# A change to a kernel

A Trainium2 kernel in raw Bass. Each change is traced through the code before it is run; then its result is given, and at the end why.

## The inputs

From the reference program:

~~~python
D_MODEL = 1024
BATCH = 1
SEQ = 256
DEPTH = 2
DEC_BATCH = 8
DEC_SEQ = 4
PAST_LEN = 2048
PAGE_SIZE = 128
N_A_LAYERS = DEPTH // 2
N_B_LAYERS = DEPTH - N_A_LAYERS
N_DENSE = (DEPTH + 1) // 2
N_MOE = DEPTH // 2
CONV_WIDTH = 31
N_HEADS = 16
HEAD_DIM = 64
N_KV_HEADS = 4
GROUP = N_HEADS // N_KV_HEADS
BLOCK = 64
TOP_N = 16
WINDOW = 512
CMP_HIDDEN = 2 * HEAD_DIM
FORCE_SCORE = 1e4
Q_BLOCK = 32
N_BUCKETS = 32
MAX_EXACT = N_BUCKETS // 2
MAX_DISTANCE = 128
D_FF = 2816
N_EXPERTS = 8
TOP_K_EXPERTS = 2
D_FF_EXPERT = 2816
KV_SLOTS = 6
PAGED_SLOTS = 4
EPS = 1e-6
NEG = -1e30
TINY = 1e-30
kernel_name = "yoco_conformer_conv_nsa_decoder_step"
~~~

The reference program's inputs, by name, type and shape:

~~~text
x_prompt: float32 [1, 256, 1024]
x_sample: float32 [8, 4, 1024]
cache_kv: float32 [160, 128, 4, 4, 64]
state_win_kv: float32 [8, 512, 2, 4, 64]
state_conv: float32 [1, 8, 30, 1024]
page_table: int32 [8, 16]
norm_mix: float32 [2, 1024]
norm_ffn: float32 [2, 1024]
norm_kv: float32 [1024]
norm_final: float32 [1024]
conv_w_pw1: float32 [1, 1024, 2048]
conv_b_pw1: float32 [1, 2048]
conv_w_dw: float32 [1, 31, 1024]
conv_b_dw: float32 [1, 1024]
conv_ln_g: float32 [1, 1024]
conv_ln_b: float32 [1, 1024]
conv_w_pw2: float32 [1, 1024, 1024]
conv_b_pw2: float32 [1, 1024]
w_kv: float32 [1024, 1536]
cmp_pos: float32 [2, 64, 64]
cmp_w1: float32 [2, 4096, 128]
cmp_w2: float32 [2, 128, 64]
nsa_w_in: float32 [1, 1024, 1072]
nsa_w_out: float32 [1, 1024, 1024]
rel_bias: float32 [32, 16]
ffn_w_gate: float32 [1, 1024, 2816]
ffn_w_up: float32 [1, 1024, 2816]
ffn_w_down: float32 [1, 2816, 1024]
moe_w_router: float32 [1, 1024, 8]
moe_w_gate: float32 [1, 8, 1024, 2816]
moe_w_up: float32 [1, 8, 1024, 2816]
moe_w_down: float32 [1, 8, 2816, 1024]
~~~

## The kernel

This version passes the check below. Parts that the changes do not touch are left out, as marked.

~~~python
import math
from contextlib import ExitStack
import numpy as np
import concourse.bass as bass
from concourse import mybir
F32 = mybir.dt.float32
I32 = mybir.dt.int32
ALU = mybir.AluOpType
ACT = mybir.ActivationFunctionType
AXX = mybir.AxisListType.X
P = 128
D = 1024
# ... lines 13 to 19 left out
NH, HD, NKV, G = 16, 64, 4, 4
KVC = NKV * HD
# ... lines 22 to 24 left out
NFREE = NBLK - 2
NBK = 32
DFF, FC = 2816, 22
NE = 8
GC = 3 * NH
EPS, NEG, TINY, FORCE = 1e-6, -1e30, 1e-30, 1e4
PAIRS = NB // 2
RING = 5
# ... lines 33 to 40 stand in the diff
    nf = np.maximum(n, 1).astype(np.float32)
    large = 16 + (np.log(nf / 16) / math.log(128 / 16) * 16).astype(np.int32)
    return np.where(n < 16, n, np.minimum(large, NBK - 1))
def constants():
    c = {}
    c["ident"] = np.eye(P)
    c["flip"] = np.eye(P)[::-1]
    y = np.arange(TOE)
    oh = np.zeros((NBK + 1, TOE))
# ... lines 50 to 53 left out
    q = np.arange(TP)
    ohc = np.zeros((NBK, 2, 4, P))
    mc = np.zeros((P, 2, 4))
    for qt in range(2):
        for n in range(4):
            d = q[qt * P:(qt + 1) * P] - (n * BLOCK + BLOCK - 1)
            ohc[bucket(d), qt, n, np.arange(P)] = 1
# ... lines 61 to 63 left out
    r = np.arange(P)
    rb, rh, rt = r // 64, (r // 4) % 16, r % 4
    def onehot(pos):
        m = np.zeros((4, NBK, len(pos)))
        for t in range(4):
            m[t, bucket(PAST + t - pos), np.arange(len(pos))] += 1
            m[t, NBK - 1] -= 1
        return m.reshape(P, -1)
    c["oh_smp"] = np.concatenate([onehot(np.arange(PAST - WIN, PAST)),
                                  onehot(PAST + np.arange(TSN) % TS),
                                  onehot(np.arange(NBLK) * BLOCK + BLOCK - 1)], 1)
    c["last_bucket"] = (np.arange(P) % NBK == NBK - 1).astype(float)[:, None]
    c["own_token"] = (np.arange(P)[:, None] // NBK == np.arange(4)[None]).astype(float)
    kb, kt = np.arange(TSN) // TS, np.arange(TSN) % TS
    mn = np.zeros((P, PAIRS, TSN))
    sel = np.zeros((TSN, PAIRS, P))
    for pr in range(PAIRS):
        mn[:, pr] = np.where((kb[None] == 2 * pr + rb[:, None]) & (kt[None] <= rt[:, None]), 0, NEG)
# ... lines 82 to 84 left out
    c["mask_win"] = np.where(np.arange(4)[None] >= rt[:, None], 0, NEG)
    c["row_head"] = (rh[:, None] == np.arange(16)[None]).astype(float)
    c["row_half"] = (rh[:, None] // 4 % 2 == np.arange(2)[None]).astype(float)
    c["same_kv"] = ((r[:, None] // 16 == r[None] // 16) & (rt[:, None] == rt[None])).astype(float)
    i = np.arange(NFREE)
    c["earlier"] = np.broadcast_to((i[None] < i[:, None]).reshape(1, -1), (P, NFREE * NFREE))
# ... lines 91 to 96 stand in the diff
def build(nc, a, out):
    ctx = ExitStack()
    with ctx:
        sem_names = {}
        def sem(name):
            if name not in sem_names:
                sem_names[name] = ctx.enter_context(nc.semaphore(name))
            return sem_names[name]
        base0 = ctx.enter_context(nc.sbuf_tensor("arena", [P, ARENA // 4], F32))
        cursor = [0]
        def view(off, *shape, parts=P):
            n = int(np.prod(shape))
# ... lines 109 to 115 left out
        def take(*shape, parts=P):
            off = cursor[0]
            cursor[0] += int(np.prod(shape))
            return view(off, *shape, parts=parts)
# ... lines 120 to 194 left out
        edge = take(NFREE)
# ... lines 196 to 200 left out
        biasc = take(2, 4, NH)
        wr = take(KD, NE)
        before = take(P)
# ... lines 204 to 209 stand in the diff
        ohtoe = take(TOE, parts=NBK + 1)
        rel33 = take(NH, parts=NBK + 1)
        ohcp = take(8, P, parts=NBK)
# ... lines 213 to 278 left out
        Ye = take(D)
# ... lines 280 to 297 left out
        rkB = take(3, NE, NE)
        HT = He.rearrange("p a b -> p (a b)")
        key8 = take(NE)
        rank8 = take(NE)
        place = take(2, NE)
        cap8 = take(NE)
        room8 = take(NE)
        sort8 = take(NE, NE)
# ... lines 306 to 314 left out
        Hs = sqflat[:, 0:8 * P].rearrange("p (a c) -> p a c", a=2)
        es = sqflat[:, 8 * P:16 * P].rearrange("p (a c) -> p a c", a=2)
# ... lines 317 to 322 left out
        zero = view(top_l0, D)
# ... lines 324 to 326 left out
        ps = ctx.enter_context(nc.psum_tensor("ps", [P, 8, 512], F32))
        xg_dram = nc.dram_tensor("xg_scratch", [(3 * NE + 2) * P, D], F32, kind="Internal").ap()
        yg_dram = nc.dram_tensor("yg_scratch", [3 * NE * P, D], F32, kind="Internal").ap()
# ... lines 330 to 334 left out
        def cols(w, c0, slot, n=256):
# ... lines 336 to 340 left out
        for j in range(4):
            for half in range(2):
                plan.append(lambda s, c=half * D + j * 256: cols(a["conv_w_pw1"][0], c, s))
        for u in range(11):
            for w in ("ffn_w_gate", "ffn_w_up"):
                plan.append(lambda s, w=w, c=u * 256: cols(a[w][0], c, s))
        for k in range(11):
            plan.append(rows2(a["ffn_w_down"][0], k))
        for j in range(6):
            plan.append(lambda s, c=j * 256: cols(a["w_kv"], c, s))
        def win_slot(s, pr, gg):
            w = a["nsa_w_in"][0]
            v = s.rearrange("p (k g q d) -> p k g q d", k=KD, g=2, q=2)
            return [(v[:, :, g2, q, :], w[:, c0:c0 + HD].rearrange("(k p) n -> p k n", p=P))
                    for q in range(2) for g2 in range(2)
                    for c0 in [512 * pr + 256 * q + HD * (2 * gg + g2)]]
        for pr in range(2):
            for gg in range(2):
                plan.append(lambda s, pr=pr, gg=gg: win_slot(s, pr, gg))
        def wout_slot(s, c0):
            w = a["nsa_w_out"][0][:, c0:c0 + 256].rearrange("(p q g d) n -> p q d g n", p=2, q=2, g=4)
            v = s.rearrange("x (p g n) -> x p g n", p=2, g=4)
            return [(v[64 * q:64 * q + 64, pr], w[pr, q]) for pr in range(2) for q in range(2)]
        for j in range(4):
            plan.append(lambda s, c=j * 256: wout_slot(s, c))
        NPRE = len(plan)
        full = [sem(f"ring_full{s}") for s in range(RING)]
        counts, need = [0] * RING, []
        for g, f in enumerate(plan):
            s = g % RING
            counts[s] += 16 * len(f(ring[:, s, :]))
            need.append((s, counts[s]))
        mfull = [(full[s], counts[s]) for s in range(RING)] + [(sem(f"kv_in{u}"), (PAIRS - 1) * (64 if u < 8 else 32))
                                                              for u in range(0, 10, 2)] + [(sem("kv_first0"), 4 * 64 + 32)]
        M0 = -(-NPRE // RING) * RING
# ... lines 376 to 383 stand in the diff
            def __call__(self, ins):
                self.n += 1
# ... lines 386 to 405 left out
        def kv_unit(eng, page, pr, u):
# ... lines 407 to 412 left out
            elif pr == 1 and u < 5:
                eng.wait_ge(sem("prompt_done"), 1)
            elif pr == 1:
# ... lines 416 to 432 left out
        def _(sp):
            def weights(g0, g1):
                for g in range(g0, g1):
                    if g >= RING:
                        sp.wait_ge(slot_used, g - RING + 1)
# ... lines 438 to 443 left out
            sp.dma_start(pagesI, a["page_table"].rearrange("b n -> (b n)").unsqueeze(0)).then_inc(sem("pt_in"), 16)
# ... lines 445 to 453 left out
            sp.wait_ge(slot_used, 8)
# ... lines 455 to 469 left out
            sp.wait_ge(sem("y_put"), YZERO)
# ... lines 471 to 479 left out
            def expert_slot(e, turn, k):
                slot = mslots[k % MRING]
                if k < 22:
                    w = a["moe_w_up" if k % 2 else "moe_w_gate"][0]
                    c0 = (k // 2) * 256
# ... lines 485 to 491 left out
            def expert_slots(e, turn, k0=0):
                for k in range(k0, 33):
                    last = k - MRING
                    sp.wait_ge(slot_used, turn * EPAD + (M0 + (4 * (last // 4) + 4 if 0 <= last < 20 else last + 1)))
                    expert_slot(e, turn, k)
            def experts(j, turn):
                e = sp.value_load(orderI[0:1, bass.ds(j, 1)], min_val=0, max_val=NE - 1)
                expert_slots(bass.ds(e, 1), turn)
            sp.wait_ge(sem("o_ready"), PAIRS)
            for k in range(MRING):
                if k < RING:
                    sp.wait_ge(slot_used, M0 + k - RING + 1)
# ... lines 504 to 520 left out
        def _(gp):
# ... lines 522 to 552 left out
            nc.gpsimd.memset(zero, 0.0).then_inc(sem("zero_made"), 1)
            gp.wait_ge(sem("zero_made"), 1)
            for b in range(3 * NE + 2):
                gp.dma_start(xg_dram[b * P:(b + 1) * P, :], zero).then_inc(sem("xg_zero"), 16)
            gp.wait_ge(sem("xg_zero"), 26 * 16)
            gp.wait_ge(sem("y_put"), YZERO)
# ... lines 559 to 579 left out
        def _(act):
# ... lines 581 to 613 left out
            for u in range(4):
                act.wait_ge(slot_used, START["pw1"] + 2 * u + 2)
# ... lines 616 to 622 left out
            def hidden_out(b):
                act.wait_ge(sem("cmp_used"), b + 1)
                bk = 2 * (b % 2)
                sc.activation(hid, ps[:, bk:bk + 2, 0:P], ACT.Copy).then_inc(sem("hid_ev"), 1)
# ... lines 627 to 633 left out
            def blocks_out(b):
                act.wait_ge(sem("co_mm"), b + 1)
                sc.activation(kcT[:, :, b, :], ps[:, 5, 0:2 * NBLK].rearrange("p (a b) -> p a b", a=2), ACT.Copy)
                sc.activation(vc[:, b, :], ps[0:NBLK, 5, 256:256 + KVC], ACT.Copy).then_inc(sem("co_ev"), 1)
# ... lines 638 to 640 left out
            for j in range(4):
                q = slice(32 * j, 32 * j + 1)
                ins = sc.activation(pz[q], ps[q, 6:8, 0:P], ACT.Copy)
            ins.then_inc(sem("pz_ready"), 1)
            act.wait_ge(sem("pb_mm"), 1)
            sc.activation(pbias, ps[:, 5, 254:256], ACT.Copy).then_inc(sem("pb_ready"), 1)
# ... lines 647 to 649 left out
            for b in range(1, NB - 1):
                hidden_out(b)
                if b == NB - 2:
                    act.wait_ge(sem("ln_sum"), 1)
                    sc.activation(rstd, ps[:, 6, 0:T], ACT.Copy, scale=1.0 / D).then_inc(sem("ln_mean"), 1)
# ... lines 655 to 659 left out
            for c in range(KD):
                if c % (KD // 2) == 0:
                    act.wait_ge(sem("ln_hat"), 1 + c // (KD // 2))
                sc.activation(xnT[:, c, :], acc[:, c, :], ACT.Silu, scale=vec[:, LNG + c:LNG + c + 1],
# ... lines 664 to 667 left out
                   .then_inc(sem("w1p_in"), 16)
                act.dma_start(w2[:, kvi, :], a["cmp_w2"][kvi]).then_inc(sem("w1p_in"), 16)
            act.wait_ge(sem("pw2_mm"), 4)
# ... lines 671 to 677 stand in the diff
                act.dma_start(dst, a[name].rearrange("p (a b) -> p a b", a=dst.shape[1])).then_inc(sem("in_att"), 16)
            for t in range(4):
                act.dma_start(rel4[32 * t:32 * t + 32, :], a["rel_bias"]).then_inc(sem("in_att"), 16)
            act.dma_start(wgate, a["nsa_w_in"][0][:, D:D + GC].rearrange("(k p) n -> p k n", p=P))\
               .then_inc(sem("in_att"), 16)
            act.dma_start(wr, a["moe_w_router"][0].rearrange("(k p) n -> p k n", p=P)).then_inc(sem("in_att"), 16)
            norm(1)
            hidden_act(NB - 1)
            def tails_out(j):
                act.wait_ge(sem("convo_mm"), j + 1)
                n, bk = (30 if j == 0 else 120), (2, 6, 2)[j]
                sc.activation(convo[0:n, j, :], ps[0:n, bk:bk + 2, :].rearrange("p a b -> p (a b)"), ACT.Copy)\
# ... lines 690 to 694 left out
            for u in range(11):
                act.wait_ge(slot_used, START["ffn"] + 2 * u + 2)
                if u >= 2:
                    act.wait_ge(sem("ffn_ev"), u - 1)
                bk = 4 * (u % 2)
                sc.activation(e0[:, u % 2], ps[:, bk:bk + 2, 0:T], ACT.Silu).then_inc(sem("ffn_exp"), 1)
# ... lines 701 to 708 stand in the diff
            act.wait_ge(sem("toe_ev"), 1)
            act.dma_start(toe_dram, toe).then_inc(sem("toe_out"), 16)
            act.wait_ge(sem("toe_out"), 16)
# ... lines 712 to 714 left out
            for j in range(6):
                act.wait_ge(slot_used, START["kv"] + j + 1)
                bk = 4 * (j % 2)
                sc.activation(kv[:, 0:2, j * KVC:(j + 1) * KVC], ps[:, bk:bk + 2, 0:KVC], ACT.Copy)
                for r in range(4):
                    c0 = j * KVC + r * HD
                    ins = sc.activation(kv[0:TSN, 2, c0:c0 + HD], ps[32 * r:32 * r + 32, bk + 2, 0:HD], ACT.Copy)
# ... lines 722 to 732 left out
            for s in range(2):
                act.wait_ge(sem("kt_mm"), s + 1)
                sc.activation(KT[:, s], ps[:, 4 + 2 * s:6 + 2 * s, 0:T], ACT.Copy).then_inc(sem("kt_ev"), 1)
# ... lines 736 to 740 left out
            for j in range(4):
                act.wait_ge(slot_used, START["win"] + j + 1)
# ... lines 743 to 756 left out
            sc.activation(part, ps[:, 0, 0:P], ACT.Copy).then_inc(sem("pch_ready"), 1)
            act.wait_ge(sem("pcmp_used"), 2)
            sc.activation(chid, ps[:, 1, 0:16], ACT.Silu, bias=pbias[:, 0:1])
            sc.activation(chidV, ps[:, 1, 16:32].rearrange("p (k n) -> p k n", k=NKV).unsqueeze(2).to_broadcast([P, NKV, NH, 4]),
                          ACT.Silu, bias=pbias[:, 1:2]).then_inc(sem("pch_ready"), 1)
# ... lines 762 to 772 left out
            def pa_turned(i):
                w, nk = i % 2, P * (i % 2 + 1)
                act.wait_ge(sem("pa_tr"), i + 2)
                sc.activation(PTp[:, w].rearrange("p (q i) c -> p q (i c)", q=2)[:, :, 0:2 * nk],
                              ps[:, 4:6, 0:2 * nk], ACT.Copy).then_inc(sem("pa_pt"), 1)
# ... lines 778 to 784 left out
            sc.activation(PTc, ps[0:64, 6, 0:2 * P].rearrange("p (a b) -> p a b", a=2), ACT.Copy).then_inc(sem("pa_pt"), 1)
# ... lines 786 to 796 left out
            for pr in range(PAIRS):
# ... lines 798 to 816 left out
                sc.activation(PTn, ps[0:TSN, 4, 0:3 * P].rearrange("p (a b) -> p a b", a=3), ACT.Copy)\
# ... lines 818 to 820 left out
            for t, (t0, n) in enumerate(TILES):
                act.wait_ge(sem("xr_mm"), t + 1)
                bk = 2 * (t % 2)
                sc.activation(Xn[0:n, t, :], ps[0:n, bk:bk + 2, :].rearrange("p a b -> p (a b)"), ACT.Copy)\
# ... lines 825 to 829 left out
            for t, (t0, n) in enumerate(TILES):
                act.wait_ge(sem("hn_mm"), t + 1)
                bk = 2 * (t % 2)
                sc.activation(hN[0:n, t, :], ps[0:n, bk:bk + 2, :].rearrange("p a b -> p (a b)"), ACT.Copy)\
                  .then_inc(sem("hn_ev"), 1)
            def rows_in(n):
                act.wait_ge(sem("xt_mm"), n)
                sc.activation(XeT, ps[:, 0:2, :].rearrange("p a (b c) -> p (a b) c", c=P), ACT.Copy).then_inc(sem("xe_ev"), 1)
            def next_rows(n):
                act.dma_start(XeN, xg_dram[bass.ds(n * P, P), :] if not isinstance(n, int) else xg_dram[n * P:(n + 1) * P, :])\
# ... lines 840 to 844 left out
            def experts(turn):
                for u in range(11):
                    v = turn * 11 + u
                    act.wait_ge(slot_used, turn * EPAD + (M0 + 2 * u + 2))
                    act.wait_ge(sem("gu_ev"), v + 1)
                    sc.activation(ee[:, u % 2], ps[:, 2 + u % 2, 0:2 * P], ACT.Silu).then_inc(sem("gu_exp"), 1)
# ... lines 851 to 899 stand in the diff
                act.wait_ge(sem("summed"), t + 1)
                sc.activation(Gs[0:n, t, 0, :], hN[0:n, t, :], ACT.Square, accum_out=ssq[0:n, t:t + 1])\
# ... lines 902 to 908 left out
        def _(dve):
# ... lines 910 to 977 left out
            every = rstd.unsqueeze(1).to_broadcast([P, KD // 2, T])
# ... lines 979 to 994 left out
            for u in range(11):
                dve.wait_ge(sem("ffn_exp"), u + 1)
                e, bk = e0[:, u % 2], 4 * (u % 2)
                v.tensor_tensor(Hf[:, 2 * u:2 * u + 2, :], e, ps[:, bk + 2:bk + 4, 0:T], ALU.mult)\
                 .then_inc(sem("ffn_ev"), 1)
            dve.wait_ge(slot_used, START["down"] + 11)
            link(v.tensor_tensor(hT, hT, ps[:, :, 0:T], ALU.add))
            dve.wait_ge(sem("in_att"), 25 * 16)
            v.memset(rel33[NBK:NBK + 1, :], NEG)
            v.tensor_tensor(RB.rearrange("p (b h t) -> p b h t", b=2, h=NH),
                            rel4.unsqueeze(1).unsqueeze(3).to_broadcast([P, 2, NH, 4]),
                            ownt.unsqueeze(1).unsqueeze(1).to_broadcast([P, 2, NH, 4]), ALU.mult)\
             .then_inc(sem("rb_ready"), 1)
# ... lines 1008 to 1013 left out
            for kvi in range(2):
                c0 = 80 * kvi
                first, second = (ident[:, c:c + 16].rearrange("p (b k) -> p k b", k=NKV) for c in (c0, c0 + 32))
                ins = v.tensor_tensor(fold[:, kvi, :].rearrange("p (k b) -> p k b", k=NKV), first, second, ALU.add)
# ... lines 1018 to 1022 left out
            link(v.tensor_tensor(biasc, ps[:, 4, 0:8 * NH].rearrange("p (a b c) -> p a b c", a=2, b=4),
                                 mneg.unsqueeze(3).to_broadcast([P, 2, 4, NH]), ALU.add))
# ... lines 1025 to 1034 left out
            for pr in range(PAIRS):
                dve.wait_ge(sem("gs_mm"), PAIRS)
                tmp = small[:, 16:64].rearrange("p (h b) -> p h b", h=NH)
                link(v.tensor_tensor(tmp, ps[:, 6, pr * GC:(pr + 1) * GC].rearrange("p (h b) -> p h b", h=NH),
                                     rowh.unsqueeze(2).to_broadcast([P, NH, 3]), ALU.mult))
# ... lines 1040 to 1049 left out
            def blocks_in():
# ... lines 1051 to 1054 left out
                v.tensor_tensor(Pc, Pc, mc.unsqueeze(3).to_broadcast([P, 2, NH, 4]), ALU.subtract)                 .then_inc(sem("pa_max"), 1)
            def blocks_out():
# ... lines 1057 to 1062 left out
                v.tensor_tensor(Pc, Pc, cs.unsqueeze(3).to_broadcast([P, 2, NH, 4]), ALU.mult).then_inc(sem("pa_p"), 1)
# ... lines 1064 to 1068 left out
            def back(i):
# ... lines 1070 to 1077 left out
                v.tensor_tensor(Sp[:, w, :, :, 0:nk], Sp[:, w, :, :, 0:nk],
                                each.unsqueeze(3).to_broadcast([P, 2, 2, nk]), ALU.mult).then_inc(sem("pa_p"), 1)
# ... lines 1080 to 1098 left out
            def blocks(pr):
# ... lines 1100 to 1102 left out
                v.tensor_reduce(sm[:, 0:1], x, AXX, ALU.max, negate=True).then_inc(sem("sc_max"), 1)
# ... lines 1104 to 1121 left out
            for pr in range(PAIRS):
# ... lines 1123 to 1145 left out
                v.tensor_reduce(sm[:, 4:5], smx[:, 5:7], AXX, ALU.max, negate=True).then_inc(sem("s_max"), 1)
# ... lines 1147 to 1172 left out
            for j in range(4):
                dve.wait_ge(slot_used, START["wout"] + j + 1)
# ... lines 1175 to 1184 left out
            v.tensor_reduce(m8[:, :, 0:1], lg, AXX, ALU.max, negate=True).then_inc(sem("rt_max"), 1)
            si, sj = lg.unsqueeze(3).to_broadcast([P, 3, NE, NE]), lg.unsqueeze(2).to_broadcast([P, 3, NE, NE])
            link(v.tensor_tensor(rkB, sj, si, ALU.is_equal))
            for t in range(3):
                ins = v.tensor_tensor(rkB[:, t], rkB[:, t], earl8.rearrange("p (a b) -> p a b", a=NE), ALU.mult)
            v.tensor_tensor(rkA, sj, si, ALU.is_gt)
            link(v.memset(small[:, 6:7], 0.0))
            link(v.tensor_tensor(rkA, rkA, rkB, ALU.add))
            link(v.tensor_reduce(rk8, rkA, AXX, ALU.add))
            v.tensor_scalar(mk8, rk8, 2.0, None, ALU.is_lt).then_inc(sem("mk_ready"), 1)
            dve.wait_ge(sem("mk_ready"), 1)
            v.memset(cap8[:, 0:1], float(P))
            v.memset(place[:, :, 0:1], 0.0)
            link(v.memset(pfx, 0.0))
            dve.wait_ge(sem("pfx_mm"), 1)
            v.tensor_copy(pfx[:, 0:2, :], ps[:, 5, 0:16].rearrange("p (t e) -> p t e", t=2))
            link(v.tensor_copy(pfx[0:TSN, 2, :], ps[0:TSN, 5, 16:24]))
# ... lines 1202 to 1223 stand in the diff
            link(v.tensor_tensor(place[:, 0], place[:, 1], cap8, ALU.add))
            link(v.tensor_tensor(far[:, 0], far[:, 0], far[:, 1], ALU.add))
            link(v.tensor_tensor(pfx, pfx, place[:, 0].unsqueeze(1).to_broadcast([P, 3, NE]), ALU.add))
            link(v.tensor_tensor(pfx, pfx, far[:, 0], ALU.add))
            for j in range(2):
                ins = v.tensor_scalar(pick[:, :, j, :], rk8, float(j), None, ALU.is_equal)
            link(ins)
            gath = rkA.rearrange("p t a b -> p t (a b)")[:, :, 0:2 * NE].rearrange("p t (j e) -> p t j e", j=2)
            link(v.tensor_tensor(gath, pick, pfx.unsqueeze(2).to_broadcast([P, 3, 2, NE]), ALU.mult))
            link(v.tensor_reduce(rid, gath, AXX, ALU.add))
            v.tensor_copy(ridI, rid.rearrange("p t j -> p (t j)")).then_inc(sem("rid_ready"), 1)
            row = place[0:1, 1]
            link(v.tensor_tensor(sort8[0:1], row.unsqueeze(1).to_broadcast([1, NE, NE]),
                                 erow[0:1].unsqueeze(2).to_broadcast([1, NE, NE]), ALU.is_equal))
            link(v.tensor_tensor(sort8[0:1], sort8[0:1], erow[0:1].unsqueeze(1).to_broadcast([1, NE, NE]), ALU.mult))
            link(v.tensor_reduce(order8[0:1], sort8[0:1], AXX, ALU.add))
# ... lines 1240 to 1242 left out
            link(v.tensor_reduce(m8[:, :, 1:2], pe8, AXX, ALU.add))
            link(v.reciprocal(m8[:, :, 1:2], m8[:, :, 1:2]))
            link(v.tensor_tensor(comb, pe8, m8[:, :, 1:2].to_broadcast([P, 3, NE]), ALU.mult))
            link(v.tensor_tensor(pick, pick, comb.unsqueeze(2).to_broadcast([P, 3, 2, NE]), ALU.mult))
            link(v.tensor_reduce(wgt, pick, AXX, ALU.add))
            link(v.tensor_tensor(key8, ps[:, 5, 24:32], cap8, ALU.subtract))
            link(v.tensor_reduce(flagf, key8, AXX, ALU.max))
            v.tensor_scalar(flag, flagf, 0.0, None, ALU.is_gt).then_inc(sem("flag_ready"), 1)
            def experts(e, turn):
                for u in range(11):
                    g = turn * 11 + u
                    dve.wait_ge(sem("gu_exp"), g + 1)
                    x, bk = ee[:, u % 2], 2 + u % 2
                    if u == 0:
                        dve.wait_ge(slot_used, turn * EPAD + M0)
                    v.tensor_tensor(He[:, 2 * u:2 * u + 2, :], x,
# ... lines 1259 to 1277 stand in the diff
                with dve.Fori(1, 3, 1) as r:
                    with dve.Fori(0, NE, 1) as e:
                        turn = r * NE + e
                        experts(e, turn)
# ... lines 1282 to 1297 left out
        def _(pe):
# ... lines 1299 to 1345 left out
            def gated(name, g0, units, first, second):
                for u in range(units):
# ... lines 1348 to 1350 left out
                    for j, off in enumerate((first, second)):
# ... lines 1352 to 1354 left out
                        ins.then_inc(slot_used, 1)
# ... lines 1356 to 1359 left out
            def hidden(b, d0, d1):
                if d0 == 0:
                    name, before = ("cmp_in0", 0) if b == 0 else ("cmp_inB", b // 2) if b % 2 else ("cmp_inA", b // 2 - 1)
                    pe.wait_ge(sem(name), (before + 1) * NPG * 16)
# ... lines 1364 to 1455 left out
            for k in range(11):
                w = slot(START["down"] + k).rearrange("p (k n) -> p k n", k=2)
                for kk in range(2):
                    for c in range(KD):
                        ins = mm(ps[:, c, 0:T], w[:, kk, c * P:(c + 1) * P], Hf[:, 2 * k + kk, :],
                                 start=(k == 0 and kk == 0), stop=(k == 10 and kk == 1))
                ins.then_inc(slot_used, 1)
            norm_sums(2, acc)
            pe.wait_ge(sem("in_att"), 25 * 16)
            pe.wait_ge(sem("rb_ready"), 1)
            mm(ps[0:NH, 3, 0:TOE], rel33, ohtoe, start=True, stop=True).then_inc(sem("toe_mm"), 1)
            for j in range(8):
                mm(ps[:, 4, j * NH:(j + 1) * NH], ohcp[:, j, :], rel33[0:NBK, :], start=True, stop=True)
            mm(ps[:, 5, 0:1], RB, lastb, start=True, stop=True).then_inc(sem("bias_mm"), 1)
            fresh.append(("norm_out", 2 * KD))
            for j in range(6):
# ... lines 1472 to 1486 left out
                ins.then_inc(slot_used, 1)
            pe.wait_ge(sem("kv_ev"), 6)
            for s in range(2):
                for pr in range(2):
                    for t, (t0, n) in enumerate(TILES):
                        c0 = (2 + 2 * s) * KVC + pr * P
                        ins = tr(ps[:, 4 + 2 * s + pr, t0:t0 + n], kv[0:n, t, c0:c0 + P], ident[0:n, 0:n])
                ins.then_inc(sem("kt_mm"), 1)
            pe.wait_ge(sem("xq_ready"), 1)
            for j in range(4):
# ... lines 1497 to 1502 left out
                ins.then_inc(slot_used, 1)
# ... lines 1504 to 1570 left out
            def pv(i):
# ... lines 1572 to 1579 left out
                for br in range(2):
                    for kt in range(qt + 1):
                        for q in range(2):
                            c0 = (3 + 2 * br) * KVC + (2 * pr + q) * HD
# ... lines 1584 to 1616 left out
            def ktr(pr, u):
# ... lines 1618 to 1624 left out
                for a2 in range(2):
                    for n in range(4):
                        c0 = k0 + n * KVC + a2 * P
# ... lines 1628 to 1707 left out
            for j in range(4):
# ... lines 1709 to 1711 left out
                ins.then_inc(slot_used, 1 if j < 3 else 1 + M0 - NPRE)
# ... lines 1713 to 1751 left out
            def eslot(turn, k):
                filled, first = mfull[k % MRING]
                pe.wait_ge(filled, turn * 48 + (first + 16 * (k // MRING + 1)))
                return mslots[k % MRING]
            def experts(turn):
                pe.wait_ge(sem("xe_ev"), turn + 1)
                for u in range(11):
                    pe.wait_ge(sem("gu_ev"), turn * 11 + (u + 1))
                    bk = 2 + u % 2
                    for j in range(2):
                        w = cols_view(eslot(turn, 2 * u + j))
                        for c in range(2):
                            dst = ps[:, bk, (2 * j + c) * P:(2 * j + c + 1) * P]
                            for k in range(KD):
                                ins = mm(dst, w[:, k, c * P:(c + 1) * P], XeT[:, k, :], start=(k == 0), stop=(k == KD - 1))
                        ins.then_inc(slot_used, 1)
                rows_in(turn + 2)
                pe.wait_ge(sem("y_ev"), turn + 1)
                pe.wait_ge(sem("gu_ev"), turn * 11 + 13)
                for k in range(11):
                    w = eslot(turn, 22 + k).rearrange("p (k n) -> p k n", k=2)
                    for kk in range(2):
                        for c in range(2):
                            ins = mm(ps[:, 4 + c, :], He[:, 2 * k + kk, :], w[:, kk, 512 * c:512 * (c + 1)],
                                     start=(k == 0 and kk == 0), stop=(k == 10 and kk == 1))
                    ins.then_inc(slot_used, 1 if k < 10 else 1 + EPAD - 33)
            pe.wait_ge(sem("hn_ev"), 3)
# ... lines 1779 to 1785 stand in the diff
                    pe.wait_ge(sem("gu_ev"), turn * 11 + (u + 3))
# ... lines 1787 to 1798 stand in the diff
                    return HT[:, c0:c0 + 32]
                pe.wait_ge(sem("xe_ev"), turn + 1)
                for u in range(11):
# ... lines 1802 to 1804 left out
                    for k in range(KD):
                        for j in range(4):
# ... lines 1807 to 1825 stand in the diff
                                ins = mm(ps[quarter(j), bk, 2 * P:4 * P], XeT[:, k, quarter(2)], (held, pair)[r][m][:, k, :],
                                         start=(k == 0), stop=(k == KD - 1), skip_group_check=True)
                        ins.then_inc(slot_used, 3)
                rows_in(turn + 2)
                pe.wait_ge(sem("y_ev"), turn + 1)
                for k in range(11):
                    if k == 1:
                        columns_out(10)
                    if k in (0, 10):
# ... lines 1835 to 1852 stand in the diff
                with pe.Fori(1, 3, 1) as r:
                    with pe.Fori(0, NE, 1) as e:
                        experts(r * NE + e)
# ... lines 1856 to 1874 left out
~~~

## The check

Each version is built for the chip and then run in the instruction-level simulator with its race detector on. The run must end, and the outputs must be finite and agree with the reference within bounds. A version can fail by a data race, a semaphore race, a deadlock, NaN or inf, wrong values, a read of memory that it has not written, or a refusal by the build. The simulator fills memory that was never written with NaN and refuses most reads of bytes that still belong to an earlier tile.

## Change 1, to the kernel above

~~~diff
--- before.py
+++ after.py
@@ -33,8 +33,12 @@
 SLOT = 2048
 EPAD = 33
 MRING = 11
-CAP = P - 32
-YZERO = 21 * 16
+CAPS = (128, 96, 96, 128, 96, 96, 128, 96)
+SMALL = [j for j in range(NE) if CAPS[j] < P]
+YZERO = (16 + len(SMALL)) * 16
+YPUT = [YZERO]
+for _c in CAPS:
+    YPUT.append(YPUT[-1] + 16 * (3 if _c == P else _c // 32))
 TOE = 2 * P + P - 1
 def bucket(dist):
     n = np.maximum(dist, 0)
@@ -91,6 +95,9 @@
     c["rank_edge"] = np.broadcast_to((i - (NFREE - 1 - (TOPN - 3))).reshape(1, -1), (P, NFREE))
     c["before"] = (np.arange(P)[:, None] < np.arange(P)[None]).astype(float)
     c["earlier8"] = np.broadcast_to((np.arange(8)[None] < np.arange(8)[:, None]).reshape(1, -1), (P, 64))
+    others = sorted(range(1, NE), key=lambda j: (-CAPS[j], j))
+    ranks = np.concatenate([np.arange(NE - 1), [P * j for j in others], [CAPS[j] for j in others]])
+    c["places"] = np.broadcast_to(ranks[None], (P, 3 * (NE - 1)))
     c["expert_row"] = np.broadcast_to(P * np.arange(NE)[None], (P, NE))
     c = {k: np.ascontiguousarray(v, np.float32) for k, v in c.items()}
     return c
@@ -204,6 +211,7 @@
         flip = take(P)
         earl8 = take(64)
         erow = take(NE)
+        ranked = take(3, NE - 1)
         assert cursor[0] * 4 <= ARENA
         C1 = CC - 2900
         cursor[0] = C1
@@ -376,8 +384,12 @@
         START = dict(pw1=0, ffn=8, down=30, kv=41, win=47, wout=51)
         assert START["wout"] + 4 == NPRE
         slot_used = sem("slot_used")
-        HROW = [(4 if u % 2 else 3 if u == 10 else 2) * P for u in range(11)]
-        HCOL = [(384 * (u // 2) + 128 * (u % 2), 384 * (u // 2) + 128 * (u % 2) + HROW[u] // 2) for u in range(11)]
+        def hrow(ng, u):
+            return P * (2 if ng == 2 else 4 if u % 2 else 3 if u == 10 else 2)
+        def hcol(ng, u):
+            return 128 * u if ng == 2 else 384 * (u // 2) + 128 * (u % 2)
+        def y_before(turn):
+            return YPUT[turn] if isinstance(turn, int) else turn * 48 + (YPUT[NE] - 48 * NE)
         class Link:
             def __init__(self, eng, name):
                 self.eng, self.sem, self.n, self.off = eng, sem(name), 0, None
@@ -671,7 +683,7 @@
             for dst, name in [(ohs, "oh_smp"), (lastb, "last_bucket"), (ownt, "own_token"), (maskw, "mask_win"),
                               (rowh, "row_head"), (rowhalf, "row_half"), (samekv, "same_kv"), (flip, "flip"),
                               (ohtoe, "oh_toe"), (rel33[0:NBK, :], "rel_bias"),
-                              (before, "before"), (earl8, "earlier8"), (erow, "expert_row"), (edge, "rank_edge")]:
+                              (before, "before"), (earl8, "earlier8"), (erow, "expert_row"), (ranked.rearrange("p a b -> p (a b)"), "places"), (edge, "rank_edge")]:
                 act.dma_start(dst, a[name]).then_inc(sem("in_att"), 16)
             for dst, name in [(maskn, "mask_new"), (rowt, "row_token"), (earlier, "earlier"), (ohcp, "oh_cmp_p"),
                               (maskc, "mask_cmp_p")]:
@@ -701,8 +713,8 @@
             act.wait_ge(sem("zero_made"), 1)
             for b in range(NE, 3 * NE):
                 act.dma_start(yg_dram[b * P:(b + 1) * P, :], zero).then_inc(sem("y_put"), 16)
-            for b in (1, 2, 4, 5, 7):
-                act.dma_start(yg_dram[b * P + CAP:(b + 1) * P, :], zero[0:P - CAP]).then_inc(sem("y_put"), 16)
+            for b in SMALL:
+                act.dma_start(yg_dram[b * P + CAPS[b]:(b + 1) * P, :], zero[0:P - CAPS[b]]).then_inc(sem("y_put"), 16)
             norm(2)
             act.wait_ge(sem("toe_mm"), 1)
             sc.activation(toe, ps[0:NH, 3, 0:TOE], ACT.Copy).then_inc(sem("toe_ev"), 1)
@@ -851,49 +863,48 @@
                 rows_in(turn + 2)
                 next_rows(turn + 2)
                 act.wait_ge(slot_used, turn * EPAD + (M0 + 33))
-                act.wait_ge(sem("y_put"), turn * 48 + YZERO)
+                act.wait_ge(sem("y_put"), y_before(turn))
                 sc.activation(Ye, ps[:, 4:6, :].rearrange("p a b -> p (a b)"), ACT.Copy).then_inc(sem("y_ev"), 1)
                 act.wait_ge(sem("y_ev"), turn + 2)
                 for r0, n in ((0, 48), (48, 48), (96, 32)):
                     act.dma_start(yg_dram[bass.ds(turn * P + r0, n), :], Ye[r0:r0 + n, :]).then_inc(sem("y_put"), 16)
-            def fewer(n, turn):
+            def fewer(n, turn, ng):
                 def columns_in(u):
-                    c0, c1 = HCOL[u]
+                    c0, cn = hcol(ng, u), hrow(ng, u) // 2
                     act.wait_ge(sem("ht_mm"), n * 11 + (u + 1))
-                    sc.activation(HT[:, c0:c1], ps[:, 7, 64:64 + c1 - c0], ACT.Copy).then_inc(sem("ht_ev"), 1)
+                    sc.activation(HT[:, c0:c0 + cn], ps[:, 7, 64:64 + cn], ACT.Copy).then_inc(sem("ht_ev"), 1)
                 for u in range(11):
                     if u:
                         columns_in(u - 1)
-                    act.wait_ge(slot_used, turn * EPAD + (M0 + (2 * u + 2 if u % 2 or u == 10 else 2 * u + 1)))
+                    act.wait_ge(slot_used, turn * EPAD + (M0 + (2 * u + 1 if ng == 3 and u % 2 == 0 and u < 10 else 2 * u + 2)))
                     act.wait_ge(sem("gu_ev"), turn * 11 + (u + 1))
-                    sc.activation(es[64:, u % 2, 0:HROW[u]], ps[0:64, 2 + u % 2, 0:HROW[u]], ACT.Silu)\
+                    sc.activation(es[64:, u % 2, 0:hrow(ng, u)], ps[0:64, 2 + u % 2, 0:hrow(ng, u)], ACT.Silu)\
                       .then_inc(sem("gu_exp"), 1)
                 rows_in(turn + 2)
                 next_rows(turn + 2)
                 columns_in(10)
                 act.wait_ge(slot_used, turn * EPAD + (M0 + 33))
-                act.wait_ge(sem("y_put"), turn * 48 + YZERO)
-                y = Ye[:, 0:3 * 256].rearrange("p (g c) -> p g c", g=3)
-                sc.activation(y, ps[:, 4:7, 0:256], ACT.Copy).then_inc(sem("y_ev"), 1)
+                act.wait_ge(sem("y_put"), y_before(turn))
+                y = Ye[:, 0:ng * 256].rearrange("p (g c) -> p g c", g=ng)
+                sc.activation(y, ps[:, 4:4 + ng, 0:256], ACT.Copy).then_inc(sem("y_ev"), 1)
                 act.wait_ge(sem("y_ev"), turn + 2)
-                for g in range(3):
+                for g in range(ng):
                     act.dma_start(yg_dram[bass.ds(turn * P + 32 * g, 32), :].rearrange("t (j c) -> j t c", j=4), y[:, g, :])\
                        .then_inc(sem("y_put"), 16)
-            with act.Fori(0, 2, 1) as h:
-                experts(h * 3)
-                with act.Fori(0, 2, 1) as s:
-                    fewer(h * 2 + s, h * 3 + (s + 1))
-            experts(6)
-            fewer(4, 7)
+            for j in range(NE):
+                if CAPS[j] == P:
+                    experts(j)
+                else:
+                    fewer(SMALL.index(j), j, CAPS[j] // 32)
             act.wait_ge(sem("flag_ready"), 1)
             over = act.value_load(flag[0:1, 0:1], min_val=0, max_val=1)
             with act.If(over):
                 with act.Fori(1, 3, 1) as r:
                     with act.Fori(0, NE, 1) as e:
                         experts(r * NE + e)
-                act.wait_ge(sem("y_put"), YZERO + 3 * NE * 48)
+                act.wait_ge(sem("y_put"), YPUT[NE] + 2 * NE * 48)
                 act.wait_ge(sem("xe_in"), (3 * NE + 2) * 16)
-            act.wait_ge(sem("y_put"), YZERO + NE * 48)
+            act.wait_ge(sem("y_put"), YPUT[NE])
             act.wait_ge(sem("xe_in"), (NE + 2) * 16)
             act.sem_inc(sem("y_all"), 1)
             for t, (t0, n) in enumerate(TILES):
@@ -1202,22 +1213,20 @@
             count = ps[:, 5, 24:32]
             link(v.scalar_tensor_tensor(out=key8, in0=count, scalar=float(NE * P), in1=erow, op0=ALU.mult, op1=ALU.subtract))
             others = slice(1, NE)
-            order = sort8[:, others, others]
-            link(v.tensor_tensor(order, key8[:, others].unsqueeze(1).to_broadcast([P, NE - 1, NE - 1]),
-                                 key8[:, others].unsqueeze(2).to_broadcast([P, NE - 1, NE - 1]), ALU.is_gt))
-            r7, c7, k7, first, second = (x[:, others] for x in (rank8, cap8, key8, place[:, 0], place[:, 1]))
-            link(v.tensor_reduce(r7, order, AXX, ALU.add))
-            v.tensor_scalar(c7, r7, 2.0, float(P - CAP), ALU.is_lt, ALU.mult)
-            v.tensor_scalar(second, r7, 0.0, 4.0, ALU.is_equal, ALU.mult)
-            v.tensor_scalar(k7, r7, 1.0, 6.0, ALU.is_equal, ALU.mult)
-            link(v.scalar_tensor_tensor(out=first, in0=r7, scalar=4.0, in1=r7, op0=ALU.is_ge, op1=ALU.add))
-            v.tensor_scalar(c7, c7, float(CAP), None, ALU.add)
-            v.tensor_tensor(k7, k7, second, ALU.add)
-            link(v.scalar_tensor_tensor(out=first, in0=r7, scalar=6.0, in1=first, op0=ALU.is_ge, op1=ALU.add))
+            order, key7 = sort8[:, others, others], key8[:, others]
+            link(v.tensor_tensor(order, key7.unsqueeze(1).to_broadcast([P, NE - 1, NE - 1]),
+                                 key7.unsqueeze(2).to_broadcast([P, NE - 1, NE - 1]), ALU.is_gt))
+            link(v.tensor_reduce(rank8[:, others], order, AXX, ALU.add))
+            link(v.tensor_tensor(order, rank8[:, others].unsqueeze(2).to_broadcast([P, NE - 1, NE - 1]),
+                                 ranked[:, 0].unsqueeze(1).to_broadcast([P, NE - 1, NE - 1]), ALU.is_equal))
+            picked = rkB.rearrange("p t a b -> p (t a b)")[:, 0:2 * (NE - 1) ** 2].rearrange("p (i a b) -> p i a b", i=2, a=NE - 1)
+            for i in range(2):
+                ins = v.tensor_tensor(picked[:, i], order, ranked[:, 1 + i].unsqueeze(1).to_broadcast([P, NE - 1, NE - 1]), ALU.mult)
+            link(ins)
+            v.tensor_reduce(cap8[:, others], picked[:, 1], AXX, ALU.add)
+            link(v.tensor_reduce(place[:, 1, others], picked[:, 0], AXX, ALU.add))
             v.tensor_scalar(room8, cap8, -1.0, float(NE * P), ALU.mult, ALU.add)
-            link(v.scalar_tensor_tensor(out=first, in0=first, scalar=-1.0, in1=k7, op0=ALU.add, op1=ALU.add))
             link(v.tensor_tensor(pfx, pfx, cap8.unsqueeze(1).to_broadcast([P, 3, NE]), ALU.subtract))
-            link(v.tensor_scalar(place[:, 1], place[:, 0], float(P), None, ALU.mult))
             link(v.tensor_scalar(far[:, 1], pfx, float(P), float((NE - 1) * P), ALU.is_ge, ALU.mult))
             link(v.scalar_tensor_tensor(out=far[:, 0], in0=pfx, scalar=0.0, in1=room8.unsqueeze(1).to_broadcast([P, 3, NE]),
                                         op0=ALU.is_ge, op1=ALU.mult))
@@ -1259,19 +1268,18 @@
                                     ps[:, bk, 2 * P:].rearrange("p (a b) -> p a b", a=2), ALU.mult)\
                      .then_inc(sem("gu_ev"), 1)
             link(v.memset(Hs[0:64], 0.0))
-            def fewer(n, turn):
+            def fewer(n, turn, ng):
                 for u in range(11):
                     dve.wait_ge(sem("gu_exp"), turn * 11 + (u + 1))
                     if u >= 2:
                         dve.wait_ge(sem("ht_mm"), n * 11 + (u - 1))
-                    v.tensor_tensor(Hs[64:, u % 2, 0:HROW[u]], es[64:, u % 2, 0:HROW[u]], ps[64:, 2 + u % 2, 0:HROW[u]],
+                    v.tensor_tensor(Hs[64:, u % 2, 0:hrow(ng, u)], es[64:, u % 2, 0:hrow(ng, u)], ps[64:, 2 + u % 2, 0:hrow(ng, u)],
                                     ALU.mult).then_inc(sem("gu_ev"), 1)
-            with dve.Fori(0, 2, 1) as h:
-                experts(h, h * 3)
-                with dve.Fori(0, 2, 1) as s:
-                    fewer(h * 2 + s, h * 3 + (s + 1))
-            experts(2, 6)
-            fewer(4, 7)
+            for j in range(NE):
+                if CAPS[j] == P:
+                    experts(j, j)
+                else:
+                    fewer(SMALL.index(j), j, CAPS[j] // 32)
             dve.wait_ge(sem("flag_ready"), 1)
             over = dve.value_load(flag[0:1, 0:1], min_val=0, max_val=1)
             with dve.If(over):
@@ -1779,7 +1787,7 @@
             rows_in(1)
             pe.sem_inc(sem("y_ev"), 1)
             pe.sem_inc(sem("gu_ev"), 2)
-            def fewer(n, turn):
+            def fewer(n, turn, ng):
                 def quarter(j):
                     return slice(32 * j, 32 * j + 32)
                 def columns_out(u):
@@ -1787,12 +1795,14 @@
                     if u:
                         pe.wait_ge(sem("ht_ev"), n * 11 + u)
                     tr(ps[:, 7, 0:P], Hs[:, u % 2, 0:P], ident)
-                    for b in range(1, HROW[u] // P):
+                    for b in range(1, hrow(ng, u) // P):
                         ins = tr(ps[:, 7, 64 + 64 * b:2 * 64 + 64 * b], Hs[64:, u % 2, b * P:(b + 1) * P], ident[64:, 64:])
                     ins.then_inc(sem("ht_mm"), 1)
                 def rows(g, u, kk):
                     c0 = 384 * (u // 2)
-                    if u == 10:
+                    if ng == 2:
+                        c0 = 128 * u + 64 * kk + 32 * g
+                    elif u == 10:
                         c0 += 64 * kk + 32 * g if g < 2 else 2 * 64 + 32 * kk
                     else:
                         c0 += 2 * 64 * (u % 2) + 64 * kk + 32 * g if g < 2 else 4 * 64 + 64 * kk + 32 * (u % 2)
@@ -1807,19 +1817,21 @@
                             m, g = divmod(j, 2)
                             ins = mm(ps[quarter(j), bk, 0:2 * P], XeT[:, k, quarter(g)], pair[m][:, k, :], start=(k == 0),
                                      stop=(k == KD - 1), skip_group_check=True)
-                    if u % 2 == 0 and u < 10:
+                    if ng == 2:
+                        ins.then_inc(slot_used, 2)
+                    elif u % 2 == 0 and u < 10:
                         ins.then_inc(slot_used, 1)
                         held = pair
                     if u:
                         columns_out(u - 1)
-                    if u == 10:
+                    if ng == 3 and u == 10:
                         for k in range(KD):
                             for j in range(4):
                                 m, h = divmod(j, 2)
                                 ins = mm(ps[quarter(j), bk, 2 * P:3 * P], XeT[:, k, quarter(2)], pair[m][:, k, h * P:(h + 1) * P],
                                          start=(k == 0), stop=(k == KD - 1), skip_group_check=True)
                         ins.then_inc(slot_used, 2)
-                    elif u % 2:
+                    elif ng == 3 and u % 2:
                         for k in range(KD):
                             for j in range(4):
                                 m, r = divmod(j, 2)
@@ -1835,18 +1847,17 @@
                         pe.wait_ge(sem("ht_ev"), n * 11 + (10 if k == 0 else 11))
                     w = eslot(turn, 22 + k).rearrange("p (k n) -> p k n", k=2)
                     for kk in range(2):
-                        for g in range(3):
+                        for g in range(ng):
                             for j in range(4):
                                 ins = mm(ps[quarter(j), 4 + g, 0:256], rows(g, k, kk),
                                          w[:, kk, 256 * j:256 * (j + 1)], start=(k == 0 and kk == 0), stop=(k == 10 and kk == 1),
                                          skip_group_check=True)
                     ins.then_inc(slot_used, 1 if k < 10 else 1 + EPAD - 33)
-            with pe.Fori(0, 2, 1) as h:
-                experts(h * 3)
-                with pe.Fori(0, 2, 1) as s:
-                    fewer(h * 2 + s, h * 3 + (s + 1))
-            experts(6)
-            fewer(4, 7)
+            for j in range(NE):
+                if CAPS[j] == P:
+                    experts(j)
+                else:
+                    fewer(SMALL.index(j), j, CAPS[j] // 32)
             pe.wait_ge(sem("flag_ready"), 1)
             over = pe.value_load(flag[0:1, 0:1], min_val=0, max_val=1)
             with pe.If(over):
~~~

### Trace

1. The hunks, in order.
- Constants: `CAP` goes; `CAPS`, `SMALL` and `YPUT` arrive, and `YZERO` is rewritten.
- `constants()`: new array `places`, shape (128, 21).
- SBUF: `ranked = take(3, NE - 1)`, 84 bytes per partition.
- `HROW`/`HCOL` become `hrow`/`hcol`; `y_before` is added.
- ACT input loop: one more tuple, `(ranked..., "places")`, and so one more DMA on `in_att`.
- ACT zero fill: loops over `SMALL`.
- ACT `fewer`: takes `ng`; the Fori loops are unrolled; the waits on `y_put` are rewritten.
- DVE ranking: table lookup through `order`, `ranked` and `picked` (which lies in `rkB`).
- DVE and PE `fewer`: take `ng`, loops unrolled; banks 2 to 7.

2. Constants by hand. `CAPS` holds 128 at 0, 3, 6 and 96 elsewhere. `SMALL` = [1, 2, 4, 5, 7], so `YZERO` = 21*16 = 336, as before. Every term of `YPUT` adds 48: 3*16 for 128, and 96//32 = 3 for 96. `YPUT[8]` = 336 + 384 = 720. For a register turn, `y_before` gives 48*turn + 336, the old expression. In the overflow branch `YPUT[NE] + 2*NE*48` = 1488, and the old figure was 336 + 24*48 = 1488. These agree.

3. Is `places` the old mapping? `others` sorts to [3, 6, 1, 2, 4, 5, 7]. In the old code rank 0 gave 0 + 4 - 1 = 3, rank 1 gave 1 + 6 - 1 = 6, ranks 2 and 3 gave 1 and 2, ranks 4 and 5 gave 4 and 5, and rank 6 gave 6 + 1 + 1 - 1 = 7. The mapping is identical. The capacities [128, 128, 96, 96, 96, 96, 96] match the old `is_lt 2.0` rule.

4. Does the lookup compute this? `order[i, j]` is 1 where key j exceeds key i, and the reduce gives rank i. Then `order[a, b]` = (rank a == b). `picked[:, 0]` multiplies by `ranked[:, 1]` (128 times the place) and reduces into `place[:, 1, others]`. `picked[:, 1]` goes to `cap8`. `picked` uses 2*49 = 98 of the 192 floats in `rkB`, whose last reader was the linked add into `rkA`. Column 0 of `cap8` and `place` comes from the memsets. `cap8` is written by an unlinked reduce just before the linked one. VectorE is strict FIFO, and the later reduce's completion is what `link` takes, so `room8` reads finished data. `place[:, 0]` is computed later from `place[:, 1] + cap8`. All operands are SBUF fp32 on partition 0 upward.

5. The new name is `ranked`. Who writes it before the lookup? Only the ACT DMA in the `in_att` loop, so the question is which wait covers that DMA. Increments before the change: the first list holds ohs, lastb, ownt, maskw, rowh, rowhalf, samekv, flip, ohtoe, rel33, before, earl8, erow, edge = 14. The second list has 5. `rel4` has 4. `wgate` and `wr` add 2. That is 25 DMAs, 400 counts, exactly the printed `dve.wait_ge(sem("in_att"), 25 * 16)` and `pe.wait_ge(sem("in_att"), 25 * 16)`.

6. After the change the first list has 15 entries, so 26 DMAs are issued and the final value is 416. Is either wait raised? Neither line stands in a hunk. The DVE line lies between the hunks at 851 and 1202, and the PE line between those at 1259 and 1779. Both remain 400.

7. What does 400 of 416 promise? In-flight DMAs here share one semaphore and ACT places no printed wait between them. The Trainium skill's DMA page states that completion is not FIFO per issuing engine, and that with several DMAs on one semaphore an intermediate value does not show which bytes have landed. Any one DMA may be missing, or up to 16 engine completions spread over several. The wait can therefore be met by different sets of increments: `rel33` missing, `wr` missing, `ranked` missing, and so on.

8. Does something else order the completion? ACT issues the list before the FFN, so in ordinary timing all 26 have landed long before DVE arrives after `START["down"] + 11`. That is timing, not an edge. The printed DVE reads of `rel4` and `ownt`, the memset of the neighbouring row of `rel33`, and PE's reads of `rel33`, `ohtoe` and `ohcp` all rest on that 400 alone. The other printed waits on DMA totals, such as `xg_zero` at 26*16, ask for everything issued. Data would probably be right, but the ordering is not proved. This is first a semaphore ambiguity, and the unordered accesses follow from it.

9. The unrolled loops. ACT calls `experts(0)`, `fewer(0,1,3)`, `fewer(1,2,3)`, `experts(3)`, `fewer(2,4,3)`, `fewer(3,5,3)`, `experts(6)`, `fewer(4,7,3)`. The old pairs (h*2+s, h*3+s+1) were (0,1), (1,2), (2,4), (3,5), then (4,7): equal. DVE calls `experts(j, j)`; its first argument goes from 0, 1, 2 to 0, 3, 6, but every wait in its printed body uses `turn`. `next_rows` accepts integers.

10. `fewer` at ng = 3. `hrow`: u=0 gives 256, u=1 gives 512, u=10 gives 384, as before. `hcol`(10) = 1920 with width 192, as before. The slot wait is 2u+1 for even u below 10 and 2u+2 otherwise, the old values. On PE, u even below 10 increments 1, u odd 3, u=10 2, giving 5*4 + 2 = 22. The branch order is kept. `ps[:, 4:4 + ng, 0:256]` is banks 4 to 6, and three y DMAs add 48. The ng == 2 arms are never reached.

11. Space: `ranked` adds 84 bytes; the arena total is not printed, and growth is small. The code that binds `a["places"]` is left out as well; `constants()` supplies the array under that name.

12. Weighing. The ranking table, the `y_put` counts and the unrolled expert turns all reproduce the passing behaviour. The fault is the 26th DMA on `in_att` against two waits still at 25*16. It exists on every schedule and is met at the DVE or PE wait after the FFN, well before routing. A data race on the loaded constants is the second reading of the same fault. The forecast is that the run is refused for a semaphore race at the `in_att` wait.

Verdict before the run: it fails with a semaphore race (chance of passing: 7 in 100).

### Result

The version failed with a semaphore race.

~~~text
SemaphoreRace: DVE (I-6031) waits for semaphore $181 in_att >= 400, which can be met by Activation (I-4278) (incremented it to 16), Activation (I-4279) (incremented it to 32), Activation (I-4280) (incremented it to 48), Activation (I-4281) (incremented it to 64), Activation (I-4282) (incremented it to 80), Activation (I-4283) (incremented it to 96), Activation (I-4284) (incremented it to 112), Activation (I-4285) (incremented it to 128), Activation (I-4286) (incremented it to 144), Activation (I-4287) (incremented it to 160), Activation (I-4288) (incremented it to 176), Activation (I-4289) (incremented it to 192), Activation (I-4290) (incremented it to 208), Activation (I-4291) (incremented it to 224), Activation (I-4292) (incremented it to 240), Activation (I-4293) (incremented it to 256), Activation (I-4294) (incremented it to 272), Activation (I-4295) (incremented it to 288), Activati
~~~

## Trying a fix

Steps 5 to 7 found this fault: the `places` load is the 26th DMA on `in_att`, while DVE's wait, the message's I-6031, still asks for 400 of 416. The message is cut inside its list of ACT increments. PE's equal wait carries the same slip, so both waits need 26 * 16.

~~~diff
--- before.py
+++ after.py
@@ -1011,5 +1011,5 @@
             dve.wait_ge(slot_used, START["down"] + 11)
             link(v.tensor_tensor(hT, hT, ps[:, :, 0:T], ALU.add))
-            dve.wait_ge(sem("in_att"), 25 * 16)
+            dve.wait_ge(sem("in_att"), 26 * 16)
             v.memset(rel33[NBK:NBK + 1, :], NEG)
             v.tensor_tensor(RB.rearrange("p (b h t) -> p b h t", b=2, h=NH),
@@ -1470,5 +1470,5 @@
                 ins.then_inc(slot_used, 1)
             norm_sums(2, acc)
-            pe.wait_ge(sem("in_att"), 25 * 16)
+            pe.wait_ge(sem("in_att"), 26 * 16)
             pe.wait_ge(sem("rb_ready"), 1)
             mm(ps[0:NH, 3, 0:TOE], rel33, ohtoe, start=True, stop=True).then_inc(sem("toe_mm"), 1)
~~~

Fourteen plus one, five, four and two DMAs make 26, so 416 is the full total and only the landing of every load meets either wait. `ranked` is then ordered before the lookup. The remaining risk is a wait on `in_att` in a left-out line, a space total, or a fault in the ranking or the unrolled turns that this one hid. The trace found those parts equal to the old ones, so a pass is likely. Chance of passing: 85 in 100.

The patched version passed the check.

The run confirms that asking for 416 at both waits clears the race and that no second fault lay behind it in the simulator; the patched version was not run on a chip. The patch cures the fault and gives up no part of the change. PE's line was not tested alone: its wait had the same gap, though its next wait, on `rb_ready`, already puts its reads behind DVE's wait.

## Why change 1 failed

The rule follows from the Trainium skill's DMA page: on a semaphore shared by DMAs in flight, with no wait that orders one behind the others, a wait on it proves that a particular one has landed only if it counts every one of them. Before the change these lines were protected because 400 was the full count.

On a chip the hole is real: the page reports stale reads when DMAs in flight share a semaphore. The long FFN before the wait makes stale data unlikely here; not run.

The trace in hindsight. The forecast was right, and by the true cause; steps 5 to 7 decided it.

Step 8 is too strong in two points. The `memset` of `rel33[NBK:NBK + 1, :]` writes a row that no load on `in_att` writes, so it does not rest on the 400. PE's reads do not rest on its own `in_att` wait alone. PE also waits for `rb_ready`, which DVE raises after its own `in_att` wait. That wait was short too, so the verdict stands. Where the text calls `places` the 26th DMA, 26 is the new total: in the order of issue it is the fourteenth load, and `wr` is the last.

The recounts hold: `YPUT[NE]` is 336 + 384 = 720, the overflow total is 720 + 768 = 1488, and the slot increments of `fewer` before its down projection sum to 5 + 15 + 2 = 22. The old place formula gives 3, 6, 1, 2, 4, 5, 7.

Step 4 leans on `link`, whose class body is left out, and step 11 on the unprinted arena total and binding of `a["places"]`. The patched version keeps all of that and passed, so the check accepts the lookup, `picked` inside `rkB`, and the unrolled turns.

To carry over. When a change adds a DMA to a list whose transfers share one semaphore, recount the DMAs on that semaphore and compare the total with each wait on it, on every engine, including waits outside the diff. A wait may leave out an increment that is ordered after the wait, or after the increments that the wait counts.
